# A change to a kernel

A Trainium2 kernel in Tile. Each change is traced through the code before it is run; then its result is given, and at the end why.

## The inputs

From the reference program:

~~~python
D_MODEL = 1024
BATCH = 1
SEQ = 2048
DEPTH = 1
N_HEADS = 16
HEAD_DIM = D_MODEL // N_HEADS
N_MIXERS = 2
CHUNK = 64
LEFT_CHUNKS = 8
BAND = (LEFT_CHUNKS + 1) * CHUNK
REL_CLIP = 128
N_REL = (CHUNK - 1) + REL_CLIP + 1
Q_BLOCK = 128
D_FF = int(math.ceil(D_MODEL * 8 / 3 / 256) * 256)
N_A_LAYERS = (DEPTH + N_MIXERS - 1) // N_MIXERS
RMS_EPS = 1e-6
kernel_name = "hybrid_chunkattn_stickbreak_trunk"
_drawn_inputs = setup_inputs
def setup_inputs(seed: int = 0) -> dict:
    key = jax.random.key(seed)
    ks = jax.random.split(key, 12)
    d, f = D_MODEL, D_FF
    nrm = lambda k, shape, fan: jax.random.normal(k, shape, jnp.float32) * (fan ** -0.5)
    gain = lambda k: 1.0 + 0.02 * jax.random.normal(k, (DEPTH, d), jnp.float32)
    return {
        "x": jax.random.normal(ks[0], (BATCH, SEQ, d), jnp.float32),
        "g_pre_mix": gain(ks[1]),
        "g_post_mix": gain(ks[2]),
        "w_qkv": nrm(ks[3], (DEPTH, d, 3 * d), d),
        "w_o": nrm(ks[4], (DEPTH, d, d), d),
        "rel_bias": 0.5 * jax.random.normal(ks[5], (N_A_LAYERS, N_HEADS, N_REL), jnp.float32),
        "g_pre_ffn": gain(ks[6]),
        "g_post_ffn": gain(ks[7]),
        "w_gate": nrm(ks[8], (DEPTH, d, f), d),
        "w_up": nrm(ks[9], (DEPTH, d, f), d),
        "w_down": nrm(ks[10], (DEPTH, f, d), f),
    }
def setup_inputs(seed=0):
    import zlib
    import numpy as np
    out = dict(_drawn_inputs(seed))
    spreads = {}
    factors = {'g_post_mix': 3.414, 'g_pre_ffn': 3.305, 'g_post_ffn': 4.957}
    for name, (base, spread) in spreads.items():
        noise = np.random.default_rng([zlib.crc32(name.encode()), seed]).standard_normal(out[name].shape)
        drawn = base * np.exp(spread * noise) if base else spread * noise
        out[name] = __import__('jax').numpy.asarray(drawn.astype(out[name].dtype))
    for name, factor in factors.items():
        out[name] = (out[name] * factor).astype(out[name].dtype)
    return out
~~~

## The kernel

This version passes the check below. Parts that the changes do not touch are left out, as marked.

~~~python
from collections import deque
from contextlib import ExitStack
import concourse.bass as bass
import concourse.tile as tile
from concourse import mybir
from concourse._compat import with_exitstack
from concourse.masks import make_identity
F32 = mybir.dt.float32
F32R = mybir.dt.float32r
I32 = mybir.dt.int32
AF = mybir.ActivationFunctionType
ALU = mybir.AluOpType
PSUM = bass.MemoryType.PSUM
DRAM = bass.MemoryType.DRAM
P = 128
D = 1024
SEQ = 2048
NH = 16
NPAIR = NH // 2
DFF = 2816
KT = D // P
HALF = 512
GROUP = 2 * HALF
NG = SEQ // GROUP
NQ = SEQ // HALF
# ... lines 26 to 32 left out
BLOCKS = ("B11", "B21", "T1", "T2", "B22", "T3", "T4")
# ... lines 34 to 50 left out
):
# ... lines 52 to 56 left out
        def dma_start(dst, src):
            last_sp[0] = nc.sync.dma_start(dst, src)
    const = ctx.enter_context(tc.tile_pool(name="const", bufs=1))
    dram = ctx.enter_context(tc.tile_pool(name="dram", bufs=1, space=DRAM))
# ... lines 61 to 74 left out
    q_d = [[dram.tile([P, 2, HALF], F32, name=f"q_{p}_{n}") for p in range(NPAIR)] for n in range(NQ)]
    k_d = [[dram.tile([P, 2, HALF], F32, name=f"k_{p}_{n}") for p in range(NPAIR)] for n in range(NQ)]
# ... lines 77 to 80 left out
    sum_d = {n: dram.tile([NF // 2, P, HALF], F32, name=f"d_{n}") for n in ("S1", "S2", "S3", "S4")}
# ... lines 82 to 106 left out
    def fetch():
# ... lines 108 to 111 left out
        for c in range(2):
            here = slice(c * 1024, c * 1024 + 1024)
            if "fp" in phase:
                part = phase["fp"].tile([P, 1024], F32, tag="w4", name=f"raw_{n}_{c}", bufs=phase["w4"])
            else:
                part = phase["ap"].tile([P, 1024], F32, tag="raw", name=f"raw_{n}_{c}", bufs=2)
# ... lines 118 to 128 left out
    class Slab:
        def __init__(self, tiles):
            self.tiles = tiles
        def part(self, which, k, c):
# ... lines 133 to 156 left out
    later = deque()
# ... lines 158 to 166 left out
    def drain():
        while later:
            later.popleft()[1]()
    def behind(w, n, lag, load, use):
        def one(k):
            def go():
                if k < n:
                    load(k)
                if k >= lag:
                    use(k - lag)
            return w * n / (n + lag), go
        return [one(k) for k in range(n + lag)]
    def pause(w):
        return [(w, lambda: None)]
    turn = [0]
    def scratch(name):
        n = turn[0] % (4 + phase.get("tmp", 0))
        turn[0] += 1
        if n >= 4:
            return phase["fp"].tile([P, HALF], F32, tag="tmp", name=name, bufs=phase["tmp"])
        return xp.tile([P, HALF], F32, tag="sc", name=name, bufs=4)
    def narrow(name):
        return scratch(name)[:, :HALF]
    def io(name):
        return xp.tile([P, HALF], F32, tag="io", name=name, bufs=3)
    def row_tile(tag, name):
        return phase["fp" if "fp" in phase else "ap"].tile([P, HALF], F32, tag=tag, name=name, bufs=1)
    def nrm_tile(name):
        return row_tile("nrm", name)
    def add_square(src, total, first, eng=dve, sq=None):
        if first:
            act.activation(total, src, AF.Square)
            return
        if sq is None:
            sq = scratch("sq")[:, : src.shape[-1]]
        act.activation(sq, src, AF.Square)
        eng.tensor_tensor(total, total, sq, op=ALU.add)
    def rstd_steps(total, dst, wait=8.0, keep=None, bank=None, extra=None, then=None):
        nb = total.shape[-1] // P
        bank = bank or norm_bank
        r = {}
        def by_token():
            pt = bank("pssq")
            for b in range(nb):
                terms = [total] if extra is None else [total, extra]
                for n, t in enumerate(terms):
                    pe.matmul(
                        pt[:, 0, b : b + 1], t[:, b * P : b * P + P], ones[:, 0:1],
                        start=n == 0, stop=n == len(terms) - 1,
                    )
            m = const.tile([P, 4], F32, tag="ms", name="ms", bufs=2)
            dve.tensor_scalar(m[:, :nb], pt[:, 0, :nb], 1.0 / D, EPS, op0=ALU.mult, op1=ALU.add)
            r[0] = const.tile([P, 4], F32, tag="rs", name="rs", bufs=2) if keep is None else keep
            pool.tensor_tensor(r[0][:, :nb], m[:, :nb], neg_half.to_broadcast([P, nb]), op=ALU.pow)
        def back():
            if then is None:
                spread(r[0], dst, bank)
            else:
                then(transposed(r[0], nb, bank))
        return [(1.0, by_token)] + pause(wait) + [(1.0, back)]
    def root_steps(total, w):
        t = {}
        def parts():
            t["hi"], t["lo"] = (narrow(n).bitcast(F32R) for n in ("hi", "lo"))
            t["ones"] = narrow("ones")[:, :P].bitcast(F32R)
            act.activation(t["ones"], ones.to_broadcast([P, P]), AF.Copy)
            split(t["hi"], t["lo"], total)
        def added():
            pt = norm_bank("sum").rearrange("p a b -> p (a b)")
            pe.matmul(pt, t["ones"], t["hi"], start=True, stop=False)
            pe.matmul(pt, t["ones"], t["lo"], start=False, stop=True)
            dve.tensor_scalar(total, pt, 0.5 / D, 0.5 * EPS, op0=ALU.mult, op1=ALU.add)
        def guess():
            t["y"], t["a"] = narrow("y"), narrow("a")
            dve.tensor_scalar(
                t["y"].bitcast(I32), total.bitcast(I32), -0.5, float(GUESS), op0=ALU.mult, op1=ALU.add
            )
        def square():
            dve.tensor_tensor(t["a"], t["y"], t["y"], op=ALU.mult)
        def scaled():
            dve.scalar_tensor_tensor(t["a"], t["a"], -1.0, total, op0=ALU.mult, op1=ALU.mult)
        def better(out):
            dve.scalar_tensor_tensor(out, t["a"], 1.5, t["y"], op0=ALU.add, op1=ALU.mult)
        steps = [parts] + [lambda: None] * 3 + [added, lambda: None, guess]
        for n in range(3):
            steps += [square, scaled, lambda n=n: better(t["y"] if n < 2 else total)]
        return [(w, f) for f in steps]
    def norm_bank(name):
        return ps.tile([P, 4, P], F32, tag="mm", name=name)
    def spread(r, dst, bank=norm_bank):
        act.activation(dst, transposed(r, dst.shape[-1] // P, bank), AF.Copy)
    def transposed(r, nb, bank):
        pt = bank("prs")
        for b in range(nb):
            pe.transpose(pt[:, b, :], r[:, b : b + 1].to_broadcast([P, P]), ident)
        return pt[:, :nb, :].rearrange("p b t -> p (b t)")
    def split(hi, lo, src, eng=dve):
        act.activation(hi, src, AF.Copy)
        eng.tensor_tensor(lo, src, hi.bitcast(F32), op=ALU.subtract)
    def hb_tile(n, dtype=F32R, shape=(2, 4, HALF)):
        n_ht[0] += 1
        pool_ = hp if n < 4 else phase["fp"]
        return pool_.tile([P, *shape], dtype, tag=f"hb{n}", name=f"hb{n}_{n_ht[0]}", bufs=1)
    class Cols:
        def __init__(self, slots):
            self.tiles = [hb_tile(n) for n in slots]
        def hi(self, k, c=slice(0, HALF)):
            return self.tiles[k // 4][:, 0, k % 4, c]
        def lo(self, k, c=slice(0, HALF)):
            return self.tiles[k // 4][:, 1, k % 4, c]
    class Post:
        def __init__(self, y, total, gain, res, dst):
            self.y, self.total, self.gain, self.res, self.dst = y, total, gain, res, dst
        def finish(self, w, share):
            def one(dt):
                def go():
                    y, io = self.y[dt], self.res[:, dt, :]
                    dve.scalar_tensor_tensor(
                        y, y, gt[:, self.gain, dt : dt + 1], self.total, op0=ALU.mult, op1=ALU.mult
                    )
                    (dve if dt % 4 < share else pool).tensor_tensor(io, io, y, op=ALU.add)
                    if dt % 2:
                        sp.dma_start(self.dst[:, dt - 1 : dt + 1, :], self.res[:, dt - 1 : dt + 1, :])
                return w, go
            return [one(dt) for dt in range(KT)]
    heads = (slice(0, 64), slice(64, 128))
    SEQ_OF = (1, 0, 2, 3)
    phase = {}
# ... lines 295 to 297 left out
    def bias_tile(n, h, t=None):
        fresh = t is not None or len(bias_bufs) < 4
        if t is None:
            if fresh:
                bias_bufs.append(phase["ap"].tile([P, 640], F32, name=f"bias{h}", bufs=1))
# ... lines 303 to 306 left out
        for n, c in enumerate((slice(64, 640), slice(0, 576))):
            e = ext_d[h : h + 1, 64 * n + c.start : 64 * n + c.start + 1]
            sp.dma_start(
# ... lines 310 to 312 left out
        return t
    def emit_v(n, m, u, t):
        act.activation(t, t, AF.Copy, scale=rs[n][:, m : m + 1])
        sp.dma_start(v_d[n][:, m, u * HALF : u * HALF + HALF], t)
    def emit_qk(n, p, which, src, t=None):
        scale = (0.125, 1.0)[which]
        if t is None:
            t = narrow("t")
        dve.tensor_tensor(t, src, rows_of[n], op=ALU.mult)
        hi, lo = (narrow(m).bitcast(F32R) for m in ("hi", "lo"))
        act.activation(hi, t, AF.Copy, scale=scale)
        dve.scalar_tensor_tensor(lo, t, scale, hi.bitcast(F32), op0=ALU.mult, op1=ALU.subtract)
        for a, part in enumerate((hi, lo)):
            part = part.bitcast(F32)
            if which == 0:
                sp.dma_start(q_d[n][p][:, a, :], part)
                continue
            for h, own in enumerate(heads):
                sp.dma_start(k_d[n][p][heads[a], h, :], part[own])
    turn_of = [1]
    st_of, ring = [], []
    def first_banks():
        ring[:] = [phase["psa"].tile([P, HALF], F32, name=f"tt{n}", bufs=1) for n in range(2)]
        st_of[:] = [phase["pss"].tile([P, 2 * HALF], F32, name=f"st{h}", bufs=1) for h in range(2)]
    def later_banks():
        stack_s.close()
        phase["pss"] = stack_s.enter_context(tc.tile_pool(name="pss1", bufs=2, space=PSUM, reuse_waits="tile"))
        st_of[:] = [phase["pss"].tile([P, 3 * HALF], F32, name="st", bufs=1)] * 2
        ring.append(phase["pss"].tile([P, HALF], F32, name="tt2", bufs=1))
    class Attend:
        def __init__(self, n, p):
            self.n, self.p = n, p
            self.prev = n > 0
            self.alone = n == SEQ_OF[0]
            self.sc = {}
            self.pT = None
        def bank(self, name):
            if self.alone and name != "t5":
                return ps.tile([P, HALF], F32, tag="mm", name="tt")
            if self.alone:
                return ring[0]
            turn_of[0] += 1
            return ring[turn_of[0] % 3]
        def load(self, begin=False):
            n, p, ap = self.n, self.p, phase.get("ap")
            if begin:
                both, rest = hb_tile(2), hb_tile(3, F32)
                self.q = both[:, 0]
                self.kk = both[:, 1].rearrange("d a c -> d (a c)").rearrange("d (h c) -> d h c", h=2)
            else:
                self.q = ap.tile([P, 4, HALF], F32R, tag="q", name=f"q_{n}_{p}", bufs=2)
                self.kk = ap.tile([P, 2, 2 * HALF], F32R, tag="k", name=f"k_{n}_{p}", bufs=2)
            src = q_d[n][p].rearrange("(h d) a c -> d h (a c)", h=2)
            for half in heads:
                sp.dma_start(self.q[half].rearrange("d (h a) c -> d h (a c)", h=2).bitcast(F32), src)
            if self.prev:
                sp.dma_start(self.kk[:, :, 0:HALF].bitcast(F32), k_d[n - 1][p])
            sp.dma_start(self.kk[:, :, HALF:].bitcast(F32), k_d[n][p])
            if begin:
                flat = rest[:, 1].rearrange("d a c -> d (a c)")
                self.bias = [bias_tile(h, h, flat[:, 640 * h : 640 * h + 640]) for h in range(2)]
            else:
                self.bias = [bias_tile(2 * jobs.index(self) + h, 2 * p + h) for h in range(2)]
            if p % 2 == 0:
                here = slice(p * P, p * P + 256)
                if begin:
                    v = rest[:, 0].rearrange("d a c -> d (a c)").rearrange("d (b c) -> d b c", b=8)
                else:
                    v = ap.tile([P, 8, 256], F32, tag="v", name=f"v_{n}_{p}", bufs=2)
                if self.prev:
                    sp.dma_start(v[:, 0:4, :], v_d[n - 1][:, :, here])
                sp.dma_start(v[:, 4:8, :], v_d[n][:, :, here])
                values[n, p // 2] = v
        def blocks(self, ib):
            if not self.prev:
                return [(r, r) for r in range(ib + 1)]
            return [(r, 4 - ib + r if r <= ib else r - 1 - ib) for r in range(5)]
        def scores(self, ib):
            ap = phase["ap"]
            q, kk = self.q, self.kk
            cols = slice(ib * P, ib * P + P)
            if self.prev:
                n, k0 = 640, ib * P
                cuts = [(P, 512, 768), (768, 1024, 1408)]
            else:
                n, k0 = (ib + 1) * P, HALF
                cuts = [(0, n), (512, 512 + n)]
            if self.alone:
                cuts = [(P, 512, 768)] * 2
            for h in range(2):
                c0, st = cuts[h][0], st_of[h]
                for a, b in zip(cuts[h][:-1], cuts[h][1:]):
                    key = slice(k0 + a - c0, k0 + b - c0)
                    pe.matmul(st[:, a:b], q[:, 2 * h, cols], kk[:, h, key], start=True, stop=False)
                    pe.matmul(st[:, a:b], q[:, 2 * h + 1, cols], kk[:, h, key], start=False, stop=True)
            rows = ap.tile([P, 8], F32, tag="rows", name="rows", bufs=4)
            for h in range(2):
                c0, st = cuts[h][0], st_of[h]
                sc = ap.tile([P, 640], F32, tag="sc", name="sc", bufs=8)
                nmax = rows[:, 4 + h : 5 + h]
                t = self.bias[h]
                rev = t[:, n - 1 :: -1] if n == 640 else t[:, 0:n][:, ::-1]
                dve.tensor_tensor_reduce(
                    out=sc[:, :n], in0=st[:, c0 : c0 + n], in1=rev, scale=-1.0, scalar=3.0e38,
                    op0=ALU.add, op1=ALU.min, accum_out=nmax,
                )
                act.activation(
                    sc[:, :n], sc[:, :n], AF.Exp, bias=nmax, scale=-1.0, accum_out=rows[:, h : h + 1]
                )
                self.sc[ib, h] = sc
            self.open = (ib, rows, n)
        def scaled(self):
            ib, rows, n = self.open
            dve.reciprocal(rows[:, 2:4], rows[:, 0:2])
            for h in range(2):
                sc = self.sc[ib, h]
                last_pool[0] = pool.tensor_scalar(
                    sc[:, :n], sc[:, :n], rows[:, 2 + h : 3 + h], 1.0, op0=ALU.mult, op1=ALU.mult
                )
        def transposed(self, ib):
# ... lines 433 to 435 left out
            cols = slice(ib * P, ib * P + P)
            sc = [self.sc.pop((ib, h)) for h in range(2)]
            blocks = self.blocks(ib)
            for h in range(2):
                part = blocks[:4]
                tt = self.bank("tt").rearrange("p (a b) -> p a b", a=4)
                for u, (r, b) in enumerate(part):
                    pe.transpose(tt[:, u, :], sc[h][:, b * P : b * P + P], ident)
                dst = self.pT[:, h, 0 : len(part), cols]
                if h == 0:
                    dve.tensor_copy(dst, tt[:, : len(part), :])
                else:
                    act.activation(dst, tt[:, : len(part), :], AF.Copy)
            self.rest = (sc, blocks[4], cols) if self.prev else None
        def fifth(self):
            if self.rest is None:
                return
            sc, (r, b), cols = self.rest
# ... lines 454 to 456 left out
            act.activation(self.pT[:, :, 4, cols], tt[:, 0:2, :], AF.Copy)
        def output(self):
# ... lines 459 to 461 left out
            for r in range(1, 5 if self.prev else 4):
                if self.prev:
                    terms.append((r, r - 1, 0, r * P))
                if r < 4:
                    terms.append((r, 4 + r, r * P, HALF))
            po = ring[1] if self.alone else self.bank("po")
            for m, (r, kb, c0, c1) in enumerate(terms):
                for h in range(2):
                    c = (p % 2) * P + h * 64
                    pe.matmul(
                        po[heads[h], c0:c1], v[:, kb, c : c + 64], self.pT[:, h, r, c0:c1],
                        start=m == 0, stop=m == len(terms) - 1,
                    )
            if p == 0:
                ats[n] = Cols(((0, 1), (2, 3))[SEQ_OF.index(n) % 2])
            act.activation(ats[n].hi(p), po, AF.Copy)
            return lambda: dve.tensor_tensor(ats[n].lo(p), po, ats[n].hi(p).bitcast(F32), op=ALU.subtract)
    def o_quarter(n):
        src = ats[n]
        last = n == SEQ_OF[-1]
        osums[n] = row_tile("osum", f"osum_{n}") if SEQ_OF.index(n) % 2 else const.tile([P, HALF], F32, name=f"osum_{n}", tag="osum", bufs=1)
        for d2 in range(KT // 2):
            w = take()
            if last and d2 == KT // 2 - 1:
                back.ahead(-2)
            for dt in (2 * d2, 2 * d2 + 1):
                pt = dense_bank(dt)
                c = slice((dt % 2) * P, (dt % 2) * P + P)
                for k in range(KT):
                    products(pt, w.hi(k, c), w.lo(k, c), src.hi(k), src.lo(k), k == 0, k == KT - 1)
# ... lines 492 to 494 left out
                    elif k == KT - 2 and dt % 2 and len(ready) > taken[0]:
                        part_split(1)
                t = io("y")
                act.activation(t, pt, AF.Copy)
                sp.dma_start(o_d[n][:, dt, :], t)
                add_square(pt, osums[n], dt == 0)
    class Blocks:
        def __init__(self, src, gain, slots):
            self.src, self.gain = src, gain
            self.slot = dict(zip(("B21", "B22", "T3", "T4", "B11", "T1", "T2"), slots))
            self.r = [const.tile([P, 4], F32, tag="hr", name="hr", bufs=8) for _ in range(2)]
            self.t, self.raw, self.done = {}, {}, set()
        def sums(self, w, on_all=False, which=range(2)):
            steps = []
            if on_all:
                self.rows = []
            for t in which:
                c = {}
                def load(k, t=t, c=c):
                    c[k] = io("sum")
                    sp.dma_start(c[k], self.src[t][:, k, :])
                def use(k, c=c):
                    if k == 0 and on_all:
                        self.total = phase["fp"].tile([P, HALF], F32, tag="tot", name="row", bufs=2)
                        self.rows.append(self.total)
                    elif k == 0:
                        self.total = nrm_tile("total")
                    add_square(c.pop(k), self.total, k == 0)
                steps += behind(w, KT, 2, load, use)
                if on_all:
                    steps.append((0.0, lambda t=t: later.extendleft(reversed(root_steps(self.rows[t], 1.5)))))
                    continue
                steps.append((5.0, lambda t=t: rstd_steps(self.total, None, keep=self.r[t])[0][1]()))
            return steps
        def spreads(self):
            self.rows = []
            def one(t):
                row = phase["fp"].tile([P, HALF], F32, tag="tot", name="row", bufs=2)
                self.rows.append(row)
                spread(self.r[t], row)
            return [(1.0, lambda t=t: one(t)) for t in range(2)]
        def column(self, dst, t, k):
            sp.dma_start(dst, self.src[t][:, k, :])
        def norm(self, dst, t, k):
            dve.scalar_tensor_tensor(
                dst, dst, gt[:, self.gain, k : k + 1], self.rows[t], op0=ALU.mult, op1=ALU.mult
            )
        def put(self, name, k, src, scale=None):
            if name not in self.t:
                self.t[name] = hb_tile(self.slot[name])
            hi, lo = (self.t[name][:, n, k, :] for n in range(2))
            if scale is None:
                split(hi, lo, src)
                return
            act.activation(hi, src, AF.Copy, scale=scale)
            dve.scalar_tensor_tensor(lo, src, scale, hi.bitcast(F32), op0=ALU.mult, op1=ALU.subtract)
        def build(self, part, w, prep, lazy=False):
            def raw(name, half, t, k0, each=1, here=(0, 4)):
                def go():
                    if name not in self.raw:
                        self.raw[name] = hb_tile(self.slot[name], F32)
                    self.raw[name, half] = self.raw[name][:, half]
                    for k in range(*here, each):
                        sp.dma_start(self.raw[name, half][:, k : k + each, :], self.src[t][:, k0 + k : k0 + k + each, :])
                return go
            def at(name, half, k):
                return self.raw[name, half][:, k, :]
            loads = {"L11": ("T3", 1, 0, 0), "L12": ("T3", 0, 1, 0), "L21": ("T4", 1, 0, 4), "L22": ("T4", 0, 1, 4)}
            if part[:3] in loads:
                if part[3:]:
                    return [(w, raw(*loads[part[:3]], 1, ((0, 2), (2, 4))[int(part[3:])]))]
                return [(w, raw(*loads[part], 4))]
# ... lines 567 to 573 left out
            def b11(k):
                if not lazy:
                    prep(0, k, at("T3", 1, k))
                self.put("B11", k, at("T3", 1, k), gain(k))
                if lazy:
                    prep(0, k, at("T3", 1, k))
            def b21(k):
                if not lazy:
                    prep(0, k + 4, at("T4", 1, k))
                self.put("B21", k, at("T4", 1, k), gain(k + 4))
                if lazy:
                    prep(0, k + 4, at("T4", 1, k))
            def t1(k):
                a, b = at("T3", 1, k), at("T3", 0, k)
                prep(1, k, b)
                dve.tensor_tensor(a, a, b, op=ALU.subtract)
                self.put("T1", k, a, gain(k))
            def t2(k):
# ... lines 592 to 597 left out
                self.put("T2", k, a)
                joined(b, b, k, c, ALU.subtract)
                joined(a, d, k + 4, a, ALU.subtract)
            def b22(k):
                self.put("B22", k, at("T4", 0, k))
            def t3_(k):
                if k < 3:
                    return
                held = [narrow("t3") for _ in range(4)]
# ... lines 607 to 612 left out
            one = {"B11": b11, "B21": b21, "T1": t1, "T2": t2, "B22": b22, "T3": t3_, "T4": t4_}[part]
# ... lines 614 to 621 left out
        def all(self, w):
            steps, c = [], {}
            def load(k):
                c[k] = [io("b11"), io("b12"), io("b22"), narrow("b21")]
                each(self.column, k)
            def each(go, k):
                for dst, t, kk in zip(c[k], (0, 1, 1, 0), (k, k, k + 4, k + 4)):
                    go(dst, t, kk)
            def one(k):
                each(self.norm, k)
                b11, b12, b22, b21 = c[k]
                for name, src in (("B11", b11), ("B22", b22), ("B21", b21)):
                    self.put(name, k, src)
            def two(k):
                b11, b12, b22, b21 = c[k]
                t3 = narrow("t3")
                dve.tensor_tensor(t3, b12, b22, op=ALU.subtract)
                dve.tensor_tensor(b12, b11, b12, op=ALU.subtract)
                self.put("T3", k, t3)
                self.put("T1", k, b12)
            def three(k):
                b11, b12, b22, b21 = c.pop(k)
                dve.tensor_tensor(b22, b22, b12, op=ALU.add)
                dve.tensor_tensor(b21, b21, b22, op=ALU.subtract)
                self.put("T2", k, b22)
                self.put("T4", k, b21)
            for k in range(4):
                steps += [(w, lambda k=k, f=f: f(k)) for f in (load, one, two, three)]
            return steps
# ... lines 651 to 654 left out
    def weight_sums():
# ... lines 656 to 663 left out
        steps = [[] for _ in range(4 * len(units) + 16)]
        for u, (src, dst) in enumerate(units):
            at = 8 * (u // 2) + u % 2
            for n, (to, a) in enumerate((("S1", "A21"), ("S3", "A11"), ("S2", "A11"), ("S4", "A12"))):
                steps[at + 2 * n].append((copy, dst[to], src[a]))
            for n, to, a in ((2, "S1", src["A22"]), (4, "S2", dst["S1"]), (5, "S3", src["A21"]), (7, "S4", dst["S2"])):
                steps[at + 2 * n].append((add, dst[to], a))
        for step in steps:
            yield [f(to, a) for f, to, a in step]
    class Stream:
        def __init__(self, items):
            self.items, self.loaded, self.made, self.used = items, [], [], 0
        def ahead(self, u):
            items, loaded, made = self.items, self.loaded, self.made
            while len(loaded) < len(items) and len(loaded) <= u + items[len(loaded)][2]:
                loaded.append(items[len(loaded)][0]())
            while len(made) < len(loaded) and len(made) <= u + items[len(made)][3]:
                made.append(items[len(made)][1](loaded[len(made)]))
# ... lines 682 to 686 left out
    def stored_items(src, key, ahead=None):
        def load(n):
            a = FACTOR[n]
            t = phase["fp"].tile([P, 1024], F32, tag="w4", name="raw4", bufs=phase["w4"])
            sp.dma_start(t, src[BLOCK_AT[a]] if a in BLOCK_AT else sums_d[key][a])
            return t
        def make(n, t):
            w = w_tile(f"w{key}_{n}")
            split_part(*w, t)
            return w
        ahead = ahead or {}
        return [(lambda n=n: load(n), lambda t, n=n: make(n, t), *ahead.get(n, (6, 3))) for n in BLOCKS]
    def block_items(src, key, early=True, ahead=None):
        r = {}
        sums_d[key] = {a: dram.tile([P, 1024], F32, name=f"s_{key}_{a}") for a in ("S1", "S2", "S3", "S4")}
        def fetch_(names):
            for a in names:
                r[a] = phase["fp"].tile([P, 1024], F32, tag="w4", name="raw4", bufs=phase["w4"])
                sp.dma_start(r[a], src[BLOCK_AT[a]])
        def sum_(name, to, a, b, op=ALU.add):
            dve.tensor_tensor(r[to], r[a], r[b], op=op)
            last_pool[0] = pool.dma_start(sums_d[key][name], r[to])
        def make(n):
            w = w_tile(f"w{key}_{n}")
            a = FACTOR[n]
            split_part(*w, r[{"S1": "A21", "S2": "A11", "S4": "A12", "S3": "A21"}.get(a, a)])
            if n == ("B11" if early else "B21"):
                sum_("S1", "A21", "A21", "A22")
                sum_("S2", "A11", "A11", "A21")
            if n == "B21":
                sum_("S4", "A12", "A12", "A11")
            if n == "T2":
                sum_("S3", "A21", "A11", "A22", ALU.subtract)
            return w
        at = {"B11": ("A11", "A12"), "B21": ("A21", "A22")}
        if not early:
            at = {"B11": ("A11",), "B21": ("A12",), "T1": ("A21", "A22")}
        ahead = ahead or {}
        return [
            (lambda n=n: fetch_(at.get(n, ())), lambda _, n=n: make(n), *ahead.get(n, (6, 3))) for n in BLOCKS
        ]
    def v_items(g):
        ahead = [{n: (8, 2 + h) for n in BLOCKS} for h in range(2)]
        if g:
            parts = [stored_items(w_v[h], f"v{h}", ahead[h]) for h in range(2)]
        else:
            parts = [block_items(w_v[h], f"v{h}", False, ahead[h]) for h in range(2)]
        return [i for pair in zip(*parts) for i in pair]
    def down_stream(g, n, c):
        a = FACTOR[n]
        def load():
            raw, cols = narrow("raw_d"), narrow("raw_a")
            sp.dma_start(raw, w_d[BLOCK_AT[a], c] if a in BLOCK_AT else sum_d[a][c])
            sp.dma_start(cols, a_d[g][n][:, c, :])
            return raw, cols
        def make(got):
            raw, cols = got
            hi, lo = (t[:, :HALF] for t in w_tile(f"d{g}_{n}_{c}"))
            split_part(hi, lo, raw)
            t = phase["fp"].tile([P, 2, HALF], F32R, tag="w4", name="a", bufs=phase["w4"])
            split(t[:, 0, :], t[:, 1, :], cols)
            return hi, lo, t
        return load, make, 4, 3
    def bank(name):
        return phase["psf"].tile([P, HALF], F32, tag="pd", name=name, bufs=6)
    def gate_up(g, b):
        big = xp.tile([P, 10, HALF], F32, tag="big", name="terms", bufs=1)
        def product(pts, name, first, after):
# ... lines 755 to 757 left out
            for i in range(2):
                for k in range(4):
                    c = slice(i * HALF + k * P, i * HALF + k * P + P)
# ... lines 761 to 768 left out
        for c in range(NC):
            p1, p5, u2 = ([big[:, 3 * n + c % 2, :], big[:, 3 * n + 2, :]] for n in range(3))
            t = {}
            if (g, c) == (0, 0):
                p1 = [narrow("p1") for _ in range(2)]
            def copy(pts, dst):
                return lambda i: act.activation(dst[i], pts[i], AF.Copy)
            def put(n):
                sp.dma_start(a_d[g][n][:, c, :], t[n])
            def c11(i):
                if i == 0:
                    t["B11"] = narrow("b11")
                    act.activation(t["B11"], pa[0], AF.Silu)
                else:
                    finish(t["B11"], pa[1])
                    put("B11")
            def u(i):
                dve.tensor_tensor(u2[i], p1[i], pb[i], op=ALU.subtract)
                dve.tensor_tensor(p5[i], p5[i], p1[i], op=ALU.add)
            def closing(pts, terms, then, op=ALU.subtract):
# ... lines 789 to 796 left out
            def sum_(n, a, b_, to=None, op=ALU.subtract):
                t[n] = narrow(n) if to is None else to
                dve.tensor_tensor(t[n], a, b_, op=op)
            def c12(x_):
                t["B12"] = x_
                sum_("T1", t["B11"], x_)
# ... lines 803 to 828 left out
    def down(g, store, between=lambda n: None):
# ... lines 830 to 833 left out
        def four(late=False):
# ... lines 835 to 838 left out
        def product(pts, first, after, parts=(whole,), tail=2):
            def part(item, m, d, here):
                hi, lo, a = item
                w = slice(d * P, d * P + P)
                products(
                    pts[d][:, here], hi[:, w], lo[:, w], a[:, 0, here], a[:, 1, here],
                    first and m == 0, m >= NC - tail - 1, not first or m >= NC - tail,
                )
                return 3 * C512 * (here.stop - here.start) / HALF
            for m in range(NC - tail):
                item = back.take()
                for d in range(4):
                    yield part(item, m, d, whole)
            items = []
            for here in parts:
                for d in range(4):
                    for m in range(tail):
                        if len(items) == m:
                            items.append(back.take())
                        yield part(items[m], NC - tail + m, d, here)
                    after(d, here)
                between_parts(here)
        def between_parts(here):
            if here.start or here.stop < HALF:
                between(1 if here.start == 0 else 2)
        def copy(pts, to):
            return lambda d, _: act.activation(to[d], pts[d], AF.Copy)
# ... lines 866 to 871 left out
        if end:
            terms = hb_tile(1, F32, (KT, HALF))
            u2 = {d: terms[:, d, :] for d in range(4)}
            u3 = {d: terms[:, 4 + d, :] for d in range(4)}
        else:
            u3 = p1
            yield from product(
                pa, False, lambda d, _: store(0, d, whole, lambda dst: act.activation(dst, pa[d], AF.Copy))
            )
            yield from product(pb, False, lambda d, _: None)
        pc = four()
        def u(d, _):
            if not end:
                u2[d] = narrow("u2")
            dve.tensor_tensor(u2[d], p1[d], pc[d], op=ALU.subtract)
        yield from product(pc, True, u)
        def c12(d, _):
# ... lines 889 to 892 left out
        def c22(d, _):
            dve.tensor_tensor(u3[d], pc[d], p1[d], op=ALU.subtract)
            store(1, 4 + d, whole, add(u3[d], p5[d], ALU.subtract))
        yield from product(pc, False, c22)
        if end:
# ... lines 898 to 900 left out
            yield from product(p2, True, lambda d, _: store(0, d, whole, add(p2[d], p1[d])))
        p4 = four(not end)
        yield from product(
            p4, True, lambda d, here: store(0, 4 + d, here, add(p4[d][:, here], u3[d][:, here])),
            (slice(0, HALF // 2), slice(HALF // 2, HALF)) if end else (whole,), 4 if end else 2,
        )
    class Late:
        def __init__(self, y, gain, res, dst, n=None):
            self.y, self.gain, self.res, self.dst, self.n = y, gain, res, dst, n
        def sums(self, w):
            c = {}
            def load(dt):
                c[dt] = io("y")
                sp.dma_start(c[dt], self.y[:, dt, :])
            def use(dt):
                if dt == 0:
                    self.total = nrm_tile("total")
                add_square(c.pop(dt), self.total, dt == 0)
            return behind(w, KT, 2, load, use)
        def rstd(self, wait):
            return [(0.0, lambda: later.extendleft(reversed(root_steps(self.total, wait))))]
        def rows(self, wait):
            def go():
                self.total = osums[self.n]
                later.extendleft(reversed(rstd_steps(self.total, self.total, wait)))
            return [(0.0, go)]
        def write(self, w, eng=dve):
            c = {}
            def load(dt):
                c[dt] = y, res = narrow("y"), io("res")
                sp.dma_start(y, self.y[:, dt, :])
                sp.dma_start(res, self.res[:, dt, :])
            def use(dt):
                y, res = c.pop(dt)
                dve.scalar_tensor_tensor(
                    y, y, gt[:, self.gain, dt : dt + 1], self.total, op0=ALU.mult, op1=ALU.mult
                )
                eng.tensor_tensor(y, res, y, op=ALU.add)
                sp.dma_start(self.dst[:, dt, :], y)
            return behind(w, KT, 2, load, use)
    rs, rows_of = [], {}
    def timed(*steps):
        placed = []
        for at, some in steps:
            for w, f in some:
                placed.append((at, f))
                at += w
        placed.sort(key=lambda s: s[0])
        out, now = [], 0.0
        for at, f in placed:
            out.append((at - now, f))
            now = at
        return out
    def values_of(g, b, big):
        s0, s1 = 2 * g, 2 * g + 1
        p1, z = ([big[:, 4 * n + m, :] for m in range(4)] for n in range(2))
        def put(n, m, u, a, b_, op=ALU.add):
            t = narrow("v")
            dve.tensor_tensor(t, a, b_, op=op)
            emit_v(n, m, u, t)
        def after(name, m, pt):
            if name == "B11":
                act.activation(p1[m], pt, AF.Copy)
            elif name == "B21":
# ... lines 965 to 967 left out
            elif name == "T2":
                dve.tensor_tensor(p1[m], p1[m], pt, op=ALU.subtract)
# ... lines 970 to 972 left out
            elif name == "T3":
                dve.tensor_tensor(p1[m], pt, p1[m], op=ALU.subtract)
                put(s1, m, 1, pt, z[m], ALU.subtract)
            else:
                put(s0, m, 1, pt, p1[m])
        for name in BLOCKS:
            b.need(name)
            w = [front.take() for _ in range(2)]
            begin = g == 0 and name == "B11"
            for part in [range(4)] if begin else [range(2), range(2, 4)]:
                pts = {m: bank("pv") for m in part}
                for m, k in [(m, k) for k in range(4) for m in part] if begin else [(m, k) for m in part for k in range(4)]:
                    tok = slice(m * P, m * P + P)
# ... lines 986 to 990 left out
    def queries_keys(g, b, big, after):
        def product(pts, name, first, then):
            hi, lo = front.take()
            for i in range(2):
                for k in range(4):
                    c = slice(i * HALF + k * P, i * HALF + k * P + P)
# ... lines 997 to 1002 left out
        for c in range(NPAIR // 2):
# ... lines 1004 to 1009 left out
            def u(i):
                dve.tensor_tensor(u2[i], p1[i], pb[i], op=ALU.subtract)
                dve.tensor_tensor(p5[i], p5[i], p1[i], op=ALU.add)
            def closing(pts, terms, n, p, op=ALU.subtract):
# ... lines 1014 to 1017 left out
            pa, pc = ([bank(n) for _ in range(2)] for n in ("pa", "pc"))
            pb = []
            def t2():
                pb.extend(bank("pb") for _ in range(2))
                return pb
            steps = (
                ("B11", lambda: pa, True, copy(pa, p1)),
                ("B21", lambda: pa, False, lambda i: emit_qk(s0, 2 * c, i, pa[i])),
                ("T1", lambda: pc, True, copy(pc, p5)),
                ("T2", t2, True, u),
# ... lines 1028 to 1036 left out
    def project():
        warm = ps.tile([P, HALF], F32, tag="mm", name="warm")
        for _ in range(20):
# ... lines 1040 to 1044 left out
        def build(g, part, w=0.0):
# ... lines 1046 to 1049 left out
        def roots_by_tokens(n, w, back, room=None):
            c = {}
            def load(b):
                if b == 0:
                    c["sum"] = const.tile([P, 4], F32, tag="ssq", name="ssq", bufs=2)
                c[b] = room or phase["fp"].tile([P, D], F32, tag="w4", name="xt", bufs=phase["w4"])
                sp.dma_start(c[b], xt[4 * n + b])
            def use(b):
# ... lines 1058 to 1060 left out
                dve.tensor_scalar(m, c["sum"], 1.0 / D, EPS, op0=ALU.mult, op1=ALU.add)
# ... lines 1062 to 1068 left out
            lag = 0 if room else 1
# ... lines 1070 to 1081 left out
        for k, (_, f) in enumerate(build(0, "B11")):
# ... lines 1083 to 1117 left out
    def ffn():
        for g in range(NG):
# ... lines 1120 to 1143 left out
            total, begun, last_sq, rows_ = [], set(), {}, [None, None]
            for t in range(2):
                sp.dma_start(res[t], x1_d[i + t])
                total.append(phase["fp"].tile([P, HALF], F32, tag="tot", name="total", bufs=2))
            def keep(t, dt, here, put):
# ... lines 1149 to 1172 left out
            def ended(n):
                if n == 0:
                    post = Post([y[1][:, dt, :] for dt in range(KT)], total[1], POST_FFN, res[1], out[i + 1])
                    later.extend(pause(6.0) + rstd_steps(post.total, post.total, 5.0) + post.finish(2.0, 2))
                    return
                drain()
                first, second = slice(0, N), slice(N, HALF)
                def hold(m):
                    return lambda r: rows_.__setitem__(m, r)
                if n == 1:
                    later.extend(pause(1.0) + roots(first, hold(0)))
# ... lines 1184 to 1189 left out
                later.extend(roots(second, hold(1)) + [(0.0, end)])
            yield from down(g, keep, ended)
            drain()
    def open_ffn(n):
        phase["w4"], phase["tmp"] = ((8, 3), (6, 5))[n]
        phase["fp"] = stack_f[n].enter_context(tc.tile_pool(name=f"fp{n}", bufs=2, reuse_waits="tile"))
        phase["psf"] = stack_f[n].enter_context(tc.tile_pool(name=f"psf{n}", bufs=2, space=PSUM, reuse_waits="tile"))
# ... lines 1197 to 1201 left out
    for g in range(NG):
        items.extend(v_items(g))
        for c in range(NPAIR // 2):
            ahead = {"B11": (6, 2), "T1": (6, 2)} if c == 0 else None
            items.extend(stored_items(w_qk[c], f"q{c}", ahead) if g else block_items(w_qk[c], f"q{c}", True, ahead))
    front, items = Stream(items), []
    for g in range(NG):
        items.extend(i for c in range(NC) for i in (stored_items if g else block_items)(w_gu[c], f"g{c}"))
        items.extend(down_stream(g, n, c) for n in down_order(g) for c in range(NC))
# ... lines 1211 to 1215 left out
    sums_, done = weight_sums(), 0.0
    for c in project():
        tick(c / (3 * C512))
        done += c / (3 * C512)
        if 110.0 < done and not 285.0 < done < 350.0 and done % 8.0 < 1.0:
# ... lines 1221 to 1223 left out
    phase.clear()
    phase["ap"] = stack_a.enter_context(tc.tile_pool(name="ap", bufs=2, reuse_waits="tile"))
    phase["psa"] = stack_a.enter_context(tc.tile_pool(name="psa", bufs=2, space=PSUM, reuse_waits="tile"))
    phase["pss"] = stack_s.enter_context(tc.tile_pool(name="pss0", bufs=2, space=PSUM, reuse_waits="tile"))
# ... lines 1228 to 1241 left out
    per = slots // NQ
    AHEAD = 3
    def ahead(t):
        if t == per:
            later_banks()
        if t < slots:
            jobs[t // 4].scores(t % 4)
            if t % 4 == 3 and t // 4 + 2 < len(jobs):
                jobs[t // 4 + 2].load()
    with tc.high_priority(offset=300):
        jobs[1].load()
    for t in range(AHEAD):
        ahead(t)
        if t < AHEAD - 1:
            jobs[0].scaled()
    for t in range(slots):
        share = left[0] / max(per - t % per - 1, 1)
        if t > 0 and t % 4 == 0:
            fill(0.5 * share)
            low = jobs[t // 4 - 1].output()
            if t % per == 0:
                n = t // per - 1
                fill(1e9)
                drain()
                work, left[0] = o_quarter(SEQ_OF[n]), KT * KT * 3 * C512
                if n > 0:
                    late = lates[SEQ_OF[n - 1]]
                    later.extend(late.rows(4.0) + late.write(3.0, pool))
                    later.extend(blocks[0].sums(2.0, which=[SEQ_OF[n - 1]]))
        if t == 16:
            fetch()
        elif t in (20, 22):
            part_split(t // 2 - 10)
        job = jobs[t // 4]
        job.transposed(t % 4)
        if t + AHEAD - 1 < slots:
            jobs[(t + AHEAD - 1) // 4].scaled()
        ahead(t + AHEAD)
        if t > 0 and t % 4 == 0:
            low()
        fill(0.5 * share)
        job.fifth()
        if t % 4 < 3:
            fill(0.5 * share)
    jobs[-1].output()()
    fill(1e9)
    drain()
    for _ in sums_:
# ... lines 1290 to 1292 left out
    phase.clear()
    open_ffn(1)
    first = lambda part, w: blocks[0].build(part, w, lambda t, k, x_: blocks[0].norm(x_, t, k))
    for part in ("L11", "L21", "L12", "L22"):
        first(part, 0.0)[0][1]()
        if part == "L11":
            fetch()
    later.extend(blocks[0].spreads() + timed(
        (3.0, first("B11", 2.5)), (15.0, first("B21", 2.5)), (28.0, first("T1", 4.0))
# ... lines 1302 to 1305 left out
    later.extend(timed(
        (0.5, first("T2", 3.0)), (13.0, first("B22", 2.0)), (22.0, first("T4", 2.0)), (31.0, first("T3", 1.0)),
# ... lines 1308 to 1313 left out
def _layout(inputs):
    import numpy as np
    a = {k: np.asarray(v) for k, v in inputs.items()}
    def rows(w):
        return np.transpose(w.reshape(-1, P, w.shape[1]), (1, 0, 2))
    wqkv, wo, wg, wu, wd = (rows(a[n][0]) for n in ("w_qkv", "w_o", "w_gate", "w_up", "w_down"))
# ... lines 1320 to 1330 left out
    return {
        "x": np.transpose(a["x"].reshape(SEQ // HALF, HALF, KT, P), (0, 3, 2, 1)),
        "xt": a["x"].reshape(SEQ // P, P, D),
        "gains": np.transpose(gains.reshape(4, KT, P), (2, 0, 1)),
# ... lines 1335 to 1349 left out
def kernel(**inputs):
# ... lines 1351 to 1356 left out
    for name in _INS:
        v = np.ascontiguousarray(laid[name])
        arrays[f"in_{name}"] = v
        args.append(nc.dram_tensor(f"in_{name}", v.shape, mybir.dt.from_np(v.dtype), kind="ExternalInput").ap())
# ... lines 1361 to 1366 left out
~~~

## The check

Each version is built for the chip and then run in the instruction-level simulator with its race detector on. The run must end, and the outputs must be finite and agree with the reference within bounds. A version can fail by a data race, a semaphore race, a deadlock, NaN or inf, wrong values, a read of memory that it has not written, or a refusal by the build. The simulator fills memory that was never written with NaN and refuses most reads of bytes that still belong to an earlier tile. Tile gives a tile its slot at its first write; tiles of one tag take their slots in the order in which the code first writes them, while other ready work may be reordered; a deadlock over slots is found when the kernel is built.

## Change 1, to the kernel above

~~~diff
--- before.py
+++ after.py
@@ -328,7 +328,7 @@
                 sp.dma_start(q_d[n][p][:, a, :], part)
                 continue
             for h, own in enumerate(heads):
-                sp.dma_start(k_d[n][p][heads[a], h, :], part[own])
+                sp.dma_start(k_d[n][p][heads[a ^ h], h, :], part[own])
     turn_of = [1]
     st_of, ring = [], []
     def first_banks():
@@ -360,11 +360,11 @@
                 self.q = both[:, 0]
                 self.kk = both[:, 1].rearrange("d a c -> d (a c)").rearrange("d (h c) -> d h c", h=2)
             else:
-                self.q = ap.tile([P, 4, HALF], F32R, tag="q", name=f"q_{n}_{p}", bufs=2)
+                self.q = ap.tile([P, 3, HALF], F32R, tag="q", name=f"q_{n}_{p}", bufs=2)
                 self.kk = ap.tile([P, 2, 2 * HALF], F32R, tag="k", name=f"k_{n}_{p}", bufs=2)
-            src = q_d[n][p].rearrange("(h d) a c -> d h (a c)", h=2)
             for half in heads:
-                sp.dma_start(self.q[half].rearrange("d (h a) c -> d h (a c)", h=2).bitcast(F32), src)
+                sp.dma_start(self.q[half, 0:2].bitcast(F32), q_d[n][p][:, 0, :].rearrange("(h d) c -> d h c", h=2))
+            sp.dma_start(self.q[:, 2].bitcast(F32), q_d[n][p][:, 1, :])
             if self.prev:
                 sp.dma_start(self.kk[:, :, 0:HALF].bitcast(F32), k_d[n - 1][p])
             sp.dma_start(self.kk[:, :, HALF:].bitcast(F32), k_d[n][p])
@@ -399,12 +399,23 @@
                 cuts = [(0, n), (512, 512 + n)]
             if self.alone:
                 cuts = [(P, 512, 768)] * 2
+            pieces = [
+                [(st_of[h], a, b, slice(k0 + a - cuts[h][0], k0 + b - cuts[h][0])) for a, b in zip(cuts[h][:-1], cuts[h][1:])]
+                for h in range(2)
+            ]
+            shared = self.prev and not self.alone
             for h in range(2):
-                c0, st = cuts[h][0], st_of[h]
-                for a, b in zip(cuts[h][:-1], cuts[h][1:]):
-                    key = slice(k0 + a - c0, k0 + b - c0)
-                    pe.matmul(st[:, a:b], q[:, 2 * h, cols], kk[:, h, key], start=True, stop=False)
-                    pe.matmul(st[:, a:b], q[:, 2 * h + 1, cols], kk[:, h, key], start=False, stop=True)
+                for m, (st, a, b, key) in enumerate(pieces[h]):
+                    joins = shared and h == 1 and m == 0
+                    pe.matmul(
+                        st[:, a:b], q[:, h, cols], kk[:, h, key], start=not joins, stop=False, skip_group_check=shared
+                    )
+            for m in range(len(pieces[0])):
+                for h, own in enumerate(heads):
+                    st, a, b, key = pieces[h][m]
+                    pe.matmul(
+                        st[:, a:b], q[own, 2, cols], kk[own, h, key], start=False, stop=True, skip_group_check=shared
+                    )
             rows = ap.tile([P, 8], F32, tag="rows", name="rows", bufs=4)
             for h in range(2):
                 c0, st = cuts[h][0], st_of[h]
~~~

### Trace

1. The hunks.
- `emit_qk`: the k store goes to `k_d[n][p][heads[a ^ h], h, :]`. This touches the DRAM layout of `k_d` only.
- `load`: tag "q" shrinks from [P, 4, HALF] to [P, 3, HALF]. Per partition half, planes 0:2 take the hi part of both heads. One new DMA fills plane 2 with the lo part over 128 partitions.
- `scores`: the matmuls split into two loops. The first holds all K=128 matmuls. The second holds new K=64 matmuls on `q[own, 2, cols]` and `kk[own, h, key]`. `start=not joins` and `skip_group_check=shared` are new. It touches the PSUM tiles `st_of`.

2. Layout of `k_d`. `heads[a ^ h]` gives: (a=0,h=0) rows 0:64, (a=1,h=0) rows 64:128, (a=0,h=1) rows 64:128, (a=1,h=1) rows 0:64. All four blocks are written once. Plane 0 is [k0 hi; k0 lo] and plane 1 is [k1 lo; k1 hi]. So `kk[own, h]` is the hi part of head h for both heads.

3. Layout of q. `q_d[n][p][:, 0, :]` viewed `(h d) c -> d h c` is [64, 2, 512], matching `self.q[half, 0:2]`. Plane h holds qh hi on both halves. Plane 2 holds q0 lo on partitions 0:64 and q1 lo on 64:128. In the `begin` case `both[:, 0]` has four planes; plane 3 is unwritten, and no matmul indexes above 2. Every byte read is loaded in `load`. The rearrange is on the DRAM side, and tag "q" shrinks.

4. Arithmetic. Loop one gives qh_hi·(kh_hi + kh_lo), whichever half holds which. Loop two adds qh_lo·kh_hi. The old code also held q_lo·k_lo. That product of two residuals is second order small, so the values stay close.

5. Written bits, case `shared` (n = 2, 3, one tile `st` of 3*HALF after `later_banks`). `cuts = [(P, 512, 768), (768, 1024, 1408)]`. A bank is 512 fp32 columns. The pieces are:
- h0 m0: 128:512, bank 0.
- h0 m1: 512:768, bank 1.
- h1 m0: 768:1024, bank 1.
- h1 m1: 1024:1408, bank 2.
Would a second start clear h0 m1? The Trainium skill, PSUM — Partial Sum Buffer, says a starting matmul clears the bits of the whole bank on the quadrants it writes. It also says a later group on disjoint columns may omit the start and then overwrites. `joins` is true for h1 m0 only. h0 m1 starts and clears bank 1, setting 512:768; h1 m0 finds 768:1024 clear and overwrites. Loop two finds all bits set and adds. The line `start=not joins` closes this.

6. Other cases. `alone` (n = 1): `st_of` holds two separate tiles of 2*HALF, with cuts 128:512 and 512:768 each. That is four banks, one start each, and loop two adds. n = 0 (`prev` false, shared tile): h0 0:n in bank 0 and h1 512:512+n in bank 1, n = 128 at ib=0 and 512 at ib=3. The groups sit in disjoint banks. Does `ahead` run an n = 0 job on the old tiles? `SEQ_OF = (1, 0, 2, 3)` and `later_banks()` runs at `t == per`, before the first scores of the second quarter. The job list itself is left out.

7. Operand legality in loop two. `q[own, 2, cols]` is [64, 128] and `kk[own, h, key]` is [64, ≤512]. Both start at partition 0 for h=0 and at 64 for h=1, so the row position matches. The output is 128 partitions within one bank. Dtypes are F32R as before. `skip_group_check` is new on these matmuls and its definition is not printed; nothing printed refuses it.

8. Neighbours on TensorE in loop two. h=0 runs on rows 0:64 and h=1 on rows 64:128, which are different row tiles. The Trainium skill, TensorE: Matmul & The Clock Gate, says matmuls on distinct row groups run concurrently, starting a few ns apart. They start and end in program order, but one does not wait for the other to end. Issue order in the `shared` case:
- (m0,h0): rows 0:64, bank 0.
- (m0,h1): rows 64:128, columns 768:1024, bank 1.
- (m1,h0): rows 0:64, columns 512:768, bank 1.
- (m1,h1): rows 64:128, bank 2.
The second and third are adjacent, come from different row tiles, and write bank 1 on all four quadrants, since M = 128.

9. Does anything keep these two apart? They write disjoint columns of one tile. Tile gives two TensorE instructions queue order only, with no semaphore between them. The kernel adds no wait or manual dependency in `scores`. The Trainium skill, PSUM — Partial Sum Buffer, states that different row tiles cannot use the same bank at once and that software must synchronise them. It measured the collision error at four or more fp32 columns per matmul; here each has 256. The first, (m0,h1), could be held behind (m0,h0) only on a shared row group, and it has none. (m1,h0) shares rows with (m0,h0), 384 columns wide, so its streaming may be delayed until that one ends. That is timing, not ordering against (m0,h1). `skip_group_check` by its name concerns accumulation groups, and it adds no wait. The pair is unordered on bank 1.

10. The same pair in the other cases. `alone`: heads use separate tiles, so consecutive row tiles hit different banks. n = 0: bank 0 then bank 1, one piece each. Both are clean. In the old code every score matmul was K=128, so the sharing of bank 1 was between full-array matmuls.

11. Readers. `tensor_tensor_reduce` reads `st[:, c0 : c0 + n]`, 128:768 and 768:1408, all written by loop one. These are cross-engine accesses to one tile, which Tile orders by bank. The DMA writes into `k_d` and `self.q` are tracked tile accesses on disjoint ranges.

12. Weighing. Layouts, shapes, written bits and values hold in steps 2 to 7. The fault is steps 8 and 9: in every `scores` call for n = 2 and 3, two K=64 matmuls from different row tiles write bank 1 of `st` back to back with nothing between them. It is first met at the first scores of quarter n = 2. A refusal over open groups is less likely, given `skip_group_check`. The forecast is a PSUM bank conflict, reported as a data race.

Verdict before the run: it fails with a data race (chance of passing: 35 in 100).

### Result

The version failed with a data race.

~~~text
PsumBankConflict: PSUM bank conflict (core 0): PE WRITE(st_5346) and the earlier PE WRITE(st_5346) both use PSUM bank 5, partitions 0-31, and nothing orders them: the earlier instruction is PE instruction #3272 and engine PE is only synchronized with PE instructions through #3256. PSUM collision: two Tensor Engine matmuls from different row tiles (stationary operands at SBUF partitions 64 and 0, tiling mode 64x128) write the same PSUM bank quadrant (partitions 0-127 and 0-127) without ordering. The PE array runs different row tiles of one tiling mode concurrently; on trn2 this is NRT error 1004 (PSUM_COLLISION) at 4 or more fp32 columns per matmul and silently wrong sums at 1-2 columns.
Prior Instruction I-6492 :  PE Matmult out=[dt.float32@st_5346_set+768:[[1536, 128], [1, 256]]] in=[dt.float32r@k_2_0_6321_set+132096:[[2048, 64], [1, 256]], dt.float32r@q_2_0_6320_set+99328:[[1536, 64], [1, 128]]] start_tensor_calc=False stop_tensor_calc=True tile_size=(64, 128) tile_position=(64, 0) 
Current Instruction I-6493 :  PE Matmult out=[dt.float32@st_5346_set+512:[[1536, 128], [1, 256]]] in=[dt.float32r@k_2_0_6321_set+384:[[2048, 64], [1, 256]], dt.float32r@q_2_0_6320_set+1024:[[1536, 64], [1, 128]]] start_tensor_calc=False stop_tensor_calc=True tile_size=(64, 128) tile_position=(0, 0) 
~~~

## Trying a fix

Steps 8 and 9 found this fault. In the message, #3272 writes `st` columns 768:1024 from partition 64 and I-6493 writes 512:768 from partition 0, both in PSUM bank 5, the trace's bank 1. Head 1 must wait until head 0's `tensor_tensor_reduce` has read that bank.

~~~diff
--- before.py
+++ after.py
@@ -405,5 +405,5 @@
             ]
             shared = self.prev and not self.alone
-            for h in range(2):
+            def whole(h):
                 for m, (st, a, b, key) in enumerate(pieces[h]):
                     joins = shared and h == 1 and m == 0
@@ -411,13 +411,23 @@
                         st[:, a:b], q[:, h, cols], kk[:, h, key], start=not joins, stop=False, skip_group_check=shared
                     )
+            def low_part(h, m):
+                own = heads[h]
+                st, a, b, key = pieces[h][m]
+                pe.matmul(
+                    st[:, a:b], q[own, 2, cols], kk[own, h, key], start=False, stop=True, skip_group_check=shared
+                )
+            early = range(1 if shared else 2)
+            for h in early:
+                whole(h)
             for m in range(len(pieces[0])):
-                for h, own in enumerate(heads):
-                    st, a, b, key = pieces[h][m]
-                    pe.matmul(
-                        st[:, a:b], q[own, 2, cols], kk[own, h, key], start=False, stop=True, skip_group_check=shared
-                    )
+                for h in early:
+                    low_part(h, m)
             rows = ap.tile([P, 8], F32, tag="rows", name="rows", bufs=4)
             for h in range(2):
                 c0, st = cuts[h][0], st_of[h]
+                if h not in early:
+                    whole(h)
+                    for m in range(len(pieces[h])):
+                        low_part(h, m)
                 sc = ap.tile([P, 640], F32, tag="sc", name="sc", bufs=8)
                 nmax = rows[:, 4 + h : 5 + h]
~~~

Head 0's reduction reads 128:768 after its matmuls, and Tile orders head 1's writes to bank 1 after that read, so the two row tiles are ordered through the Vector engine. Head 1's opening matmul still finds clear bits and overwrites. No tile or byte is added. The remaining risks are the dropped residual product, the accumulation flags when the bank is read between the heads, and a second fault later in the run. A pass is likelier than not. Chance of passing: 82 in 100.

The patched version passed the check.

The pass confirms the order through the Vector engine, and that the values stay within bounds; the patched version was not run on a chip. The patch cures the fault but adds more order than needed: for n = 2 and 3 head 1's K=128 matmuls, which change 1 issued before head 0's read, also move behind it, and the K=64 matmuls of the two heads in one call can no longer run side by side. "Head 1 must wait" is too strong: any wait that lets one row tile finish its write to the bank before the other begins would do.

## Why change 1 failed

The rule, from the Trainium skill, PSUM — Partial Sum Buffer, is that different row tiles may not write one bank at the same time, and that software must order them; queue order is not enough. The same cuts stand in the kernel before the change, where every score matmul used all 128 rows, so no two row tiles existed. A chip can meet this fault too: that page measured `PSUM_COLLISION` for such pairs.

The trace in hindsight. Steps 8 and 9 decided it, and step 12 placed the first conflict in quarter n = 2, as reported. Step 6 took the job order from `SEQ_OF` with the job list left out. Step 7 noted that the definition of `skip_group_check` is not printed, and step 9 took it on its name; the first result settles that the build accepted it and that it did not silence the bank check. That run stopped at the conflict, before the outputs were compared. The patched version keeps the dropped lo·lo product of step 4 and the `start=not joins` of step 5, and its outputs agreed within bounds.

To carry over. When a change turns full-array matmuls into matmuls on different row tiles, such as K=64 at partitions 0 and 64, map each output's columns to its PSUM bank of 512 fp32 columns and check whether two different row tiles write the same bank with no wait between them.
